# A change to a kernel

A Trainium2 kernel in raw Bass. Each change is traced through the code before it is run; then its result is given, and at the end why.

## The inputs

From the reference program:

~~~python
D_MODEL = 1024
BATCH = 1
SEQ = 512
DEPTH = 2
PLE_DIM = 256
N_EVEN = (DEPTH + 1) // 2
N_ODD = DEPTH // 2
A_WIDTH = D_MODEL // 2
A_GROUPS = 4
A_GROUP_DIM = A_WIDTH // A_GROUPS
A_CHUNK = 128
B_HEADS = 4
B_HEAD_DIM = (D_MODEL // 2) // B_HEADS
B_WIDTH = B_HEADS * B_HEAD_DIM
B_CONV = 4
B_CHUNK = 64
C_HEADS = 8
C_HEAD_DIM = D_MODEL // (2 * C_HEADS)
C_VALUE_DIM = 2 * C_HEAD_DIM
Q_BLOCK = 128
D_FF = 4 * D_MODEL
EVEN_IN = 2 * A_WIDTH + 4 * B_WIDTH + 2 * B_HEADS
NORM_EPS = 1e-6
RES_SCALE = 0.5
CHUNK = 64
CONV_DIM = D_MODEL // 2
CONV_WIDTH = 3
HG_HEADS = 4
HG_DK = 128
HG_DV = (D_MODEL // 2) // HG_HEADS
HG_FDIM = HG_HEADS * HG_DK
HG_WIDTH = HG_HEADS * HG_DV
SB_HEADS = 16
SB_HEAD_DIM = D_MODEL // SB_HEADS
SB_WIDTH = SB_HEADS * SB_HEAD_DIM
D_FF_2 = 4 * D_MODEL
N_EVEN_2 = (DEPTH + 1) // 2
N_ODD_2 = DEPTH // 2
AB_IN = 3 * CONV_DIM + 2 * HG_FDIM + 2 * HG_WIDTH
AB_MIX = CONV_DIM + HG_WIDTH
EPS = 1e-6
_drawn_inputs = setup_inputs
def setup_inputs(seed=0):
    out = dict(first_inputs(seed))
    for name, value in second_inputs(seed + 1).items():
        if name != "x":
            out[name + "_2"] = value
    return out
def setup_inputs(seed=0):
    import zlib
    import numpy as np
    out = dict(_drawn_inputs(seed))
    spreads = {}
    factors = {'gmlp_v_gain': 3.249,
     'attn_q_gain': 2.854,
     'attn_k_gain': 3.046,
     'ln_ple': 4.688,
     'norm_mix_2': 6.713,
     'norm_mlp_2': 46.01,
     'hg_norm_2': 200.0,
     'lb_logits_2': 8.0,
     'q_norm_2': 200.0,
     'k_norm_2': 200.0,
     'w_qkv_2': 8.0,
     'w_out_c_2': 8.0}
    for name, (base, spread) in spreads.items():
        noise = np.random.default_rng([zlib.crc32(name.encode()), seed]).standard_normal(out[name].shape)
        drawn = base * np.exp(spread * noise) if base else spread * noise
        out[name] = __import__('jax').numpy.asarray(drawn.astype(out[name].dtype))
    for name, factor in factors.items():
        out[name] = (out[name] * factor).astype(out[name].dtype)
    return out
~~~

## The kernel

This version passes the check below. Parts that the changes do not touch are left out, as marked.

~~~python
import math
from contextlib import ExitStack
import concourse.bass as bass
from concourse import mybir
F32 = mybir.dt.float32
F32R = mybir.dt.float32r
I32 = mybir.dt.int32
U32 = mybir.dt.uint32
ALU = mybir.AluOpType
ACT = mybir.ActivationFunctionType
AX_X = mybir.AxisListType.X
P = 128
T = 512
# ... lines 14 to 22 left out
class Steps:
    def __init__(self, sem, names, first=0):
        self.sem, self.names, self.n, self.first = sem, list(names), 0, first
        assert len(set(self.names)) == len(self.names)
    def __call__(self, name):
        assert self.names[self.n % len(self.names)] == name, (self.names[self.n % len(self.names)], name)
        self.n += 1
        return self.sem, 1
    def at(self, unit, name):
# ... lines 32 to 37 stand in the diff
    for name, count in [("ln_mix_e", ND), ("ln_mix_o", ND), ("ln_mlp", 2 * ND), ("ln_ple", 2 * ND),
                        ("gmlp_v_gain", 4), ("gdn_out_gain", 1), ("gdn_conv", 48), ("attn_sub_gain", 1),
                        ("attn_q_gain", 1), ("attn_k_gain", 1),
# ... lines 41 to 45 left out
        index[name] = at
        rows.append((name, at, count))
        at += count
    return rows, index, -(-at // P)
def program(nc: bass.Bass, dram, out, upto="end"):
    rows, col, n_tables = vector_rows()
    ctx = ExitStack()
    with ctx:
        def sb(name, shape, dt=F32):
            return ctx.enter_context(nc.sbuf_tensor(name, shape, dt))
        def sem(name):
            return ctx.enter_context(nc.semaphore(name))
        h = sb("h", [P, ND, T])
        x_hi = sb("x_hi", [P, ND, T], F32R)
        x_lo = sb("x_lo", [P, ND, T], F32R)
        m_hi = sb("m_hi", [P, ND, T], F32R)
        m_lo = sb("m_lo", [P, ND, T], F32R)
# ... lines 63 to 74 stand in the diff
        ident_r = sb("ident_r", [P, P], F32R)
        barred = sb("barred", [P, P], F32R)
        level = sb("level", [P, LEVELS, P])
        level0_low = sb("level0_low", [P, P])
        vt = sb("vt", [P, n_tables * P])
        idx = sb("idx", [P, P])
        small = sb("small", [P, 96])
        mod = sb("mod", [P, 96])
        mod_gain = sb("mod_gain", [P, 4 * ND])
        beta_nat = sb("beta_nat", [P, NT, 4])
        g_nat = sb("g_nat", [P, NT, 4])
        gc_nat = sb("gc_nat", [P, NT, 4])
# ... lines 87 to 105 left out
        class Phases:
            def __init__(self, eng, me):
                self.eng, self.me, self.n = eng, me, 0
# ... lines 109 to 153 left out
        arena_start = nc.sbuf_base
# ... lines 155 to 177 left out
        s_xor_t = take([P])
# ... lines 179 to 416 left out
        slot_mark, slot_marked = sb("slot_mark", [P, 2]), sem("slot_marked")
# ... lines 418 to 470 left out
        def cut_mlp(pool, i):
            for c in range(6):
# ... lines 473 to 479 left out
                pool.wait_ge(*std_cut(i, c, "hi"))
# ... lines 481 to 492 left out
        def dense(pe, q, j, hi, lo, rhs_ready=None, ks=range(ND), wide=False, apart=None, passed=None):
# ... lines 494 to 515 left out
        def dense_pair(pe, first, second, hi, lo, rhs_ready, wide=False, within=None, ahead=None, lag=3, within_at=5,
                       passed=None):
# ... lines 518 to 687 left out
        def ada_finish(v, layer):
# ... lines 689 to 693 left out
            nc.vector.tensor_tensor(shift_cut[:, layer, :, 1], shift, shift_cut[:, layer, :, 0].bitcast(F32), ALU.subtract
# ... lines 695 to 700 left out
        def link(ins):
            chain[0] += 1
            ins.then_inc(setup_dve, 1)
# ... lines 704 to 709 stand in the diff
            link(nc.vector.tensor_scalar(ident[:, :], idx[:, :], 0.0, None, ALU.is_equal))
            nc.vector.tensor_copy(small[:, 33:34], ones[:, 0:1]).then_inc(consts_ready, 1)
            link(nc.vector.tensor_scalar(upper[:, :], idx[:, :], 0.0, None, ALU.is_ge))
            link(nc.vector.tensor_scalar(upper_s[:, :], idx[:, :], 0.0, None, ALU.is_gt))
            link(nc.vector.tensor_copy(ident_r[:, :], ident[:, :]))
            nc.vector.tensor_copy(small[:, 33:34], ones[:, 0:1]).then_inc(consts_ready, 1)
            link(nc.vector.tensor_scalar(barred[:, :], upper[:, :], -BIG, None, ALU.mult))
            link(nc.vector.tensor_scalar(lower_s[:, :], idx[:, :], 0.0, None, ALU.is_lt))
# ... lines 718 to 726 left out
            for k in range(ND):
                v.wait_ge(first_hi, k + 1)
                nc.vector.scalar_tensor_tensor(out=x_lo[:, k, :], in0=ps[2 + k % 4][:, :], scalar=vt[:, k:k + 1],
                                               in1=x_hi[:, k, :].bitcast(F32), op0=ALU.mult, op1=ALU.subtract
                                               ).then_inc(first_lo, 1)
        def tables_vector(v):
# ... lines 733 to 741 left out
            nc.vector.tensor_tensor(gates_lo[:, :, :], gates_w[:, :, :], gates_hi[:, :, :].bitcast(F32), ALU.subtract
                                    ).then_inc(gates_split, 1)
# ... lines 744 to 750 stand in the diff
            for lv in range(LEVELS - 1, 0, -1):
                link(nc.vector.tensor_tensor(level[:, lv, :], level[:, lv, :], level[:, lv - 1, :], ALU.subtract))
# ... lines 753 to 756 left out
        def small_first(v):
# ... lines 758 to 760 left out
            nc.vector.tensor_copy(small[:, 34:35], ones[:, 0:1]).then_inc(for_act, 1)
# ... lines 762 to 766 left out
            nc.vector.tensor_copy(small[:, 35:36], ones[:, 0:1]).then_inc(for_act, 1)
# ... lines 768 to 780 left out
        norm_pe = Steps(sem("norm_pe"), ["sum"], first=1)
        norm_act = Steps(sem("norm_act"), [f"sq{k}" for k in range(ND)] + ["ln", "rstd"], first=1)
        norm_dve = Steps(sem("norm_dve"), [f"acc{k}" for k in range(1, ND - 2)], first=1)
        full_act = Steps(sem("full_act"), [f"hi{k}" for k in range(ND)])
        full_dve = Steps(sem("full_dve"), ["t0", "t1"] + sum(([f"lo{k}", f"t{k + 2}"] for k in range(6)), []) + ["lo6", "lo7"])
        raw_hi, raw_lo, raw_sum = sem("raw_hi"), sem("raw_lo"), sem("raw_sum")
        X, M = (x_hi, x_lo), (m_hi, m_lo)
        RAW_INTO = {1: X, 2: X, 3: M, 4: X, 5: X, 7: X, 9: X}
# ... lines 789 to 806 left out
        def shift_rows(pe, i):
            pe.wait_ge(shift_split, 2 * SHIFTED.index(i) + 2)
            for j in range(2):
                pe.wait_ge(*std_cut(SHIFTED.index(i) + 2, j))
# ... lines 811 to 816 left out
        def shift_turn(pe, i):
            pe.wait_ge(shift_kept, SHIFTED.index(i) + 1)
# ... lines 819 to 836 left out
        def raw_low(v, i, k):
            if i in RAW_INTO:
                hi, lo = RAW_INTO[i]
                v.wait_ge(raw_hi, ND * RAW.index(i) + k + 1)
# ... lines 841 to 848 left out
        def norm_add_last(v, i):
            if i in RAW_INTO:
# ... lines 851 to 856 left out
                v.wait_ge(raw_sum, 2 * RAW.index(i) + 1)
# ... lines 858 to 880 left out
        def norm_tensor(pe, i):
            if i in RAW_INTO:
                pe.wait_ge(raw_sum, 2 * RAW.index(i) + 2)
                nc.tensor.matmul(norm_bank(i)[:, :], ones[:, :], rb[:, 1, :], start=True, stop=True).then_inc(*norm_pe("sum"))
# ... lines 885 to 890 left out
            nc.tensor.matmul(norm_bank(i)[:, :], ones[:, :], sq[:, 0, :], start=False, stop=True).then_inc(*norm_pe("sum"))
            if i >= 6:
                idle_passes(14)
        def norm_root(act, i):
            act.wait_ge(*norm_pe.at(i, "sum"))
# ... lines 896 to 899 left out
        def norm_scalar(act, i):
            if i in SHIFTED:
                act.wait_ge(shift_rowed, SHIFTED.index(i) + 1)
                nc.scalar.activation(shift_row[:, :], ps[6][0:2, 0:2 * P], ACT.Copy).then_inc(shift_kept, 1)
# ... lines 904 to 910 left out
        def full(v, i, k, tiles):
            f = FULL.index(i)
            if k >= 3:
                v.wait_ge(*full_dve.at(f, f"lo{k - 3}"))
            nc.vector.scalar_tensor_tensor(out=full_tile(i, k, tiles), in0=h[:, k, :], scalar=norm_gain(i, k)[0], in1=rs[:, :],
                                           op0=ALU.mult, op1=ALU.mult).then_inc(*full_dve(f"t{k}"))
        def full_low(v, i, k, tiles):
            f = FULL.index(i)
            v.wait_ge(*full_act.at(f, f"hi{k}"))
            if i in SHIFTED:
                v.wait_ge(*raw_passed(i, k))
            nc.vector.scalar_tensor_tensor(out=x_lo[:, k, :], in0=full_tile(i, k, tiles), scalar=norm_gain(i, k)[1],
                                           in1=x_hi[:, k, :].bitcast(F32), op0=ALU.add,
                                           op1=ALU.subtract).then_inc(*full_dve(f"lo{k}"))
            if k + 2 < ND:
                full(v, i, k + 2, tiles)
        def full_high(act, i, k, tiles):
            act.wait_ge(*full_dve.at(FULL.index(i), f"t{k}"))
            if i in SHIFTED:
                act.wait_ge(*raw_passed(i, k))
            nc.scalar.activation(x_hi[:, k, :], full_tile(i, k, tiles), ACT.Identity,
                                 bias=norm_gain(i, k)[1]).then_inc(*full_act(f"hi{k}"))
        def norm_vector(v, i):
            if i in SHIFTED:
                v.wait_ge(shift_turned, SHIFTED.index(i) + 1)
# ... lines 936 to 973 left out
        def half_part(pe, name, half, n, places, mixed=None):
            q, j = quads[name] + half, n // 2
            bank = half_bank(name, half, n)
            hi, lo = M
# ... lines 978 to 1044 left out
        def mlp_tensor(pe, i, norm_before):
# ... lines 1046 to 1074 left out
            def product(hp, what, out, b_hi, b_lo, start=True, stop=True):
                n = place(hp, what)
                pe.wait_ge(*low_cut(i, hp, what))
                hi, lo = half_slot(w_hi, n), half_slot(w_lo, n)
# ... lines 1079 to 1096 left out
            def g_product(hp, c):
# ... lines 1098 to 1105 left out
                hi, lo = half_slot(w_hi, n), half_slot(w_lo, n)
# ... lines 1107 to 1171 left out
        def mlp_scalar(act, i, norm_before, next_norm):
            def std_mid(n):
                act.wait_ge(*std_at(i, f"free{n}"))
                if n >= 2:
                    act.wait_ge(*std_at(i, f"lo{n - 2}"))
                nc.scalar.activation(tt[:, n % 2, :], sq[:, n % 2, :], ACT.Square).then_inc(std_act, 1)
                act.wait_ge(*std_acted(i, "sq", n))
                nc.scalar.activation(m_hi[:, n, :], tt[:, n % 2, :], ACT.Copy).then_inc(std_act, 1)
            def t_high(p):
                act.wait_ge(*t_at(i, f"sum{8 * (p // 2) + 6 + p % 2}"))
                nc.scalar.activation(xt_hi[:, p, :], t_pair(p), ACT.Copy).then_inc(t_act, 1)
            def g_high(hp, c):
# ... lines 1184 to 1187 left out
                nc.scalar.activation(half_slot(w_hi, n), g_half(hp, c), ACT.Copy).then_inc(ml_hi, 1)
            def high(hp, what):
# ... lines 1190 to 1195 left out
                nc.scalar.activation(half_slot(w_hi, n), pair_block(hp, what), ACT.Copy).then_inc(ml_hi, 1)
            def snap(hp, what, dst):
# ... lines 1198 to 1200 left out
                nc.scalar.activation(dst, first_sum[:, FIRST], ACT.Copy).then_inc(ml_snap, 1)
            def pair_mid(hp, which):
# ... lines 1203 to 1208 left out
                act.wait_ge(*(pair_out(i, hp - 1, f"lo{which}") if hp > 1 else std_at(i, "lo5")))
                nc.scalar.activation(tt[:, which, :], sq[:, which, :], ACT.Square).then_inc(ml_act, 1)
                act.wait_ge(*pair_act(i, hp, f"sq{which}"))
                nc.scalar.activation(m_hi[:, mid_tile(hp) + which, :], tt[:, which, :], ACT.Copy).then_inc(ml_act, 1)
# ... lines 1213 to 1292 left out
        def mlp_vector(v, i, layer2, norm_before, next_norm):
            def std_out(n):
# ... lines 1295 to 1301 left out
                elif n < 2:
                    nc.vector.tensor_tensor(relu, bank[:, :], rs[:, :], ALU.mult).then_inc(first_scaled, 1)
                    v.wait_ge(first_scaled, 2 * SHIFTED.index(norm_before) + n + 1)
# ... lines 1305 to 1308 left out
            def std_rest(n):
                v.wait_ge(*std_acted(i, "hi", n))
                nc.vector.tensor_tensor(m_lo[:, n, :], tt[:, n % 2, :], m_hi[:, n, :].bitcast(F32), ALU.subtract
                                        ).then_inc(std_dve, 1)
            def t_sums(two):
# ... lines 1314 to 1317 left out
                for p in pairs:
# ... lines 1319 to 1321 left out
                    nc.vector.tensor_tensor(t[:, T1], t[:, T1], t[:, T3], ALU.subtract).then_inc(t_dve, 1)
                for p in pairs:
                    t = t_pair(p)
                    v.wait_ge(*t_at(i, f"sum{at + p % 2}"))
                    nc.vector.scalar_tensor_tensor(out=t[:, T2], in0=t[:, T2], scalar=shift(2 * p + 1), in1=t[:, T1],
                                                   op0=ALU.add, op1=ALU.subtract).then_inc(t_dve, 1)
                for p in pairs:
                    t = t_pair(p)
                    v.wait_ge(*t_at(i, f"sum{at + 2 + p % 2}"))
                    nc.vector.scalar_tensor_tensor(out=t[:, T4], in0=t[:, T4], scalar=shift(2 * p + 1), in1=t[:, T2],
                                                   op0=ALU.add, op1=ALU.subtract).then_inc(t_dve, 1)
                for p in pairs:
                    t = t_pair(p)
                    nc.vector.scalar_tensor_tensor(out=t[:, T3], in0=t[:, T2], scalar=shift(2 * p), in1=t[:, T3],
                                                   op0=ALU.subtract, op1=ALU.subtract).then_inc(t_dve, 1)
            def t_low(p):
                v.wait_ge(*t_acted(i, "hi", p))
# ... lines 1339 to 1589 left out
        def gmlp_tensor(pe):
            dense_pair(pe, *gmlp_chunks(0), x_hi, x_lo, normed(0), ahead=lambda k: y_turn(pe, k + 4) if k < 4 else None)
            for g in range(4):
# ... lines 1593 to 1603 left out
                nc.tensor.matmul(ps[2][:, :], ones[:, :], gm_v, start=True, stop=True).then_inc(*gmlp_pe("mean"))
# ... lines 1605 to 1608 left out
                nc.tensor.matmul(ps[3][:, :], ones[:, :], sq[:, 0, :], start=True, stop=True).then_inc(*gmlp_pe("var"))
# ... lines 1610 to 1625 left out
                pe.wait_ge(*gmlp_act.at(g, "nat"))
# ... lines 1627 to 1641 left out
        def gmlp_scalar(act):
# ... lines 1643 to 1652 left out
            def high(g):
                act.wait_ge(*gmlp_dve.at(g, "us"))
                nc.scalar.activation(m_hi[:, g, :], tt[:, 0, :], ACT.Copy).then_inc(gm_hi, 1)
            front(0)
            for g in range(4):
# ... lines 1658 to 1672 left out
                nc.scalar.activation(gm_nat.rearrange("p b t -> p (b t)"), ps[4][:, :], ACT.Copy).then_inc(*gmlp_act("nat"))
# ... lines 1674 to 1765 left out
        def gates_raw(act):
            act.wait_ge(*gates_pe.at(0, "logits"))
            nc.scalar.activation(ga_raw[0:8, :], ps[6][0:8, :], ACT.Copy).then_inc(*gates_act("raw"))
# ... lines 1769 to 1824 left out
        delta_out_act = Steps(sem("delta_out_act"), ["o_raw", "o_sq", "o_ln", "o_rs", "o_hi"])
# ... lines 1826 to 1833 left out
        def delta_rows(pe, u):
            pe.wait_ge(*dfront_dve.at(u, "gtri"))
            if u >= 2:
                pe.wait_ge(*delta_out_act.at(u - 2, "o_ln"))
# ... lines 1838 to 1842 left out
        def delta_k_sum(pe, u):
# ... lines 1844 to 1846 left out
            nc.tensor.matmul(ps[6][:, :], ones[:, :], sq[:, 1, :], start=True, stop=True).then_inc(*dfront_pe("k_sum"))
        def delta_q_sum(pe, u):
# ... lines 1849 to 1851 left out
            nc.tensor.matmul(ps[7][:, :], ones[:, :], sq[:, 0, :], start=True, stop=True).then_inc(*dfront_pe("q_sum"))
        def delta_summed(pe, u):
            pe.wait_ge(*delta_out_act.at(u, "o_sq"))
            nc.tensor.matmul(ps[3][:, :], ones[:, :], dl_w, start=True, stop=True).then_inc(delta_o_sum, 1)
# ... lines 1856 to 1967 left out
        def delta_z_raw(act, u):
            act.wait_ge(*done(quads["delta"] + u, 3))
            nc.scalar.activation(dl_z, ps[1][:, :], ACT.Copy).then_inc(bank_free[3], 1)
        def delta_scalar(act):
# ... lines 1972 to 1974 left out
            def o_high(u):
                act.wait_ge(*delta_out_dve.at(u, "o_g"))
                nc.scalar.activation(m_hi[:, 4 + u, :], tt[:, 0, :], ACT.Copy).then_inc(*delta_out_act("o_hi"))
            for u in range(4):
# ... lines 1979 to 1983 left out
                def taken(dst, bank, step, n=T):
                    act.wait_ge(*delta_pe.at(u, {"y": "turn"}.get(step[0], step[0]) + step[1:]))
                    nc.scalar.activation(dst, ps[bank][:, 0:n], ACT.Copy).then_inc(*delta_act(step))
# ... lines 1987 to 2026 left out
                nc.scalar.activation(dl_o, ps[2][:, :], ACT.Copy).then_inc(*delta_out_act("o_raw"))
                act.wait_ge(*delta_out_act.at(u, "o_raw"))
                nc.scalar.activation(dl_w, dl_o, ACT.Square).then_inc(*delta_out_act("o_sq"))
# ... lines 2030 to 2067 left out
        def delta_decays(v, u):
# ... lines 2069 to 2073 left out
            nc.vector.tensor_tensor(kdcol, blocks(ps[2][:, :])[:, :, P - 1:P].rearrange("p b o -> p (b o)"), gccol,
                                    ALU.subtract).then_inc(*dfront_dve("kd_arg"))
# ... lines 2076 to 2084 left out
        def delta_k_normal(v, u):
            v.wait_ge(*dfront_act.at(u, "k_rs"))
            nc.vector.tensor_tensor(dl_k, dl_k, rb[:, 1, :], ALU.mult).then_inc(*dfront_dve("k_n"))
        def delta_q_normal(v, u):
            v.wait_ge(*dfront_act.at(u, "q_rs"))
            nc.vector.scalar_tensor_tensor(out=dl_q, in0=dl_q, scalar=float(P) ** -0.5, in1=rb[:, 0, :],
                                           op0=ALU.mult, op1=ALU.mult).then_inc(*dfront_dve("q_n"))
        def delta_vector(v):
            def gated(u):
                v.wait_ge(*delta_out_act.at(u, "o_rs"))
# ... lines 2095 to 2099 left out
            def rest(u):
                v.wait_ge(*delta_out_act.at(u, "o_hi"))
                nc.vector.tensor_tensor(m_lo[:, 4 + u, :], tt[:, 0, :], m_hi[:, 4 + u, :].bitcast(F32),
                                        ALU.subtract).then_inc(*delta_out_dve("o_lo"))
            for u in range(4):
# ... lines 2105 to 2116 left out
                nc.vector.tensor_tensor(dl_at, ps[4][:, :], dl_dtb, ALU.mult).then_inc(*delta_dve("at"))
# ... lines 2118 to 2171 left out
                for b in range(3):
# ... lines 2173 to 2183 left out
                    nc.vector.tensor_tensor(dl_vn[:, s], dl_u[:, s], ps[4][:, s], ALU.subtract
# ... lines 2185 to 2192 left out
        OUT_BESIDE = {(6, 2): ([(0, range(0, 2))], [(0, range(2, 4))]), (6, 3): ([(1, range(0, 2))], [(1, range(2, 4))]),
                      (7, 0): ([(2, range(4))], [(3, range(4))]), (7, 1): ([(4, range(0, 2))], [(4, range(2, 4))]),
                      (7, 2): ([(5, range(0, 2))], [(5, range(2, 4))]), (7, 3): ([(6, range(4))], [(7, range(4))])}
# ... lines 2196 to 2207 stand in the diff
                return quads[self.quad] + n // 4, n % 4
            def from_raw(self, x, w):
                return self.raw and x != "v" and w < 2
            def part(self, pe, x, w, ks):
                if w >= 8:
                    return
                n = QKV_ORDER.index((x, w))
                q, j = self.chunk(x, w)
                hi, lo = M if self.from_raw(x, w) else X
# ... lines 2217 to 2219 left out
                for k in ks:
                    if self.raw and (x, w) == ("v", 0):
                        pe.wait_ge(*full_dve.at(FULL.index(3), f"lo{k}"))
# ... lines 2223 to 2236 left out
                            (("q", u + 2, range(6, 8)), ("k", u + 2, range(0, 3))),
                            (("k", u + 2, range(3, 6)), ("k", u + 2, range(6, 8))))[i][half]
                self.part(pe, x, w, ks)
# ... lines 2240 to 2260 stand in the diff
                    pe.wait_ge(*self.k_rooted.at(w + 1, "k_ln"))
                else:
# ... lines 2263 to 2269 left out
            def taken(self, act, x, w, buf):
# ... lines 2271 to 2273 left out
                nc.scalar.activation(buf, bank[:, :], ACT.Copy).then_inc(bank_free[j % 4], 1)
# ... lines 2275 to 2280 left out
            def squared(self, act, x, w):
                if w >= 8:
                    return
                buf, root, c = (self.q[w % 2], self.q_rooted, 0) if x == "q" else (self.k[w % 2], self.k_rooted, 1)
                if not self.from_raw(x, w):
# ... lines 2286 to 2291 stand in the diff
                act.wait_ge(self.q_summed, w + 1)
                rsqrt(act, self.q_rooted, w, "q", bank[:, :], rb[:, 0, :], tt[:, 1, :], 1.0 / 64)
            def k_root(self, act, w, bank):
                if w >= 8:
                    return
                act.wait_ge(self.k_summed, w + 1)
                rsqrt(act, self.k_rooted, w, "k", bank[:, :], rb[:, 1, :], tt[:, 2, :], 1.0 / 64)
            def v_natural(self, act, w):
                act.wait_ge(self.v_turned, w + 1)
                nc.scalar.activation(self.nat, self.v_bank(w)[:, :], ACT.Copy).then_inc(self.v_nat, 1)
            def q_normal(self, v, w, gain):
                v.wait_ge(*self.q_rooted.at(w, "q_rs"))
                nc.vector.scalar_tensor_tensor(out=self.q[w % 2], in0=self.q[w % 2], scalar=gain, in1=rb[:, 0, :],
                                               op0=ALU.mult, op1=ALU.mult).then_inc(self.q_n, 1)
            def k_normal(self, v, w, gain):
                v.wait_ge(*self.k_rooted.at(w, "k_rs"))
# ... lines 2308 to 2318 left out
        at_q, at_k = [take([T]) for _ in range(2)], [take([T]) for _ in range(2)]
        at_v, at_nat = take([T]), take([T])
        at_pr = [take([2, T]) for _ in range(3)]
# ... lines 2322 to 2332 stand in the diff
            return at_small[:, c:c + 2]
        def at_bank(u):
            return ps[1] if u < 7 else ps[7]
        def attn_constants():
# ... lines 2337 to 2339 left out
            link(last)
            link(nc.vector.tensor_scalar(at_o, at_bias, 0.0, BIG, ALU.is_lt, ALU.mult))
# ... lines 2342 to 2349 stand in the diff
                if g >= N_ITEMS:
                    return
# ... lines 2352 to 2357 left out
                for r in range(2):
                    half = slice(64 * r, 64 * r + 64)
                    last = nc.tensor.matmul(pair[g % 3][:, r, 0:n], at_q[u % 2][half, b * P:(b + 1) * P],
                                            at_k[u % 2][half, 0:n], start=True, stop=True)
                last.then_inc(at_z, 1)
            def values(u):
                pe.wait_ge(at_kept, NT * u + NT)
                pe.wait_ge(f.v_nat, u + 1)
                if u + 2 < 8:
                    pe.wait_ge(*f.q_rooted.at(u + 2, "q_ln"))
# ... lines 2368 to 2380 left out
            for g in range(N_ITEMS):
# ... lines 2382 to 2392 left out
                if (u, i) == (7, 1):
                    pe.wait_ge(*half_added("out_o", 0, 3))
# ... lines 2395 to 2403 left out
        def attn_scalar(act):
            f = at_front
            def exps(g):
# ... lines 2407 to 2410 left out
                for r in range(2):
                    nc.scalar.activation(at_pr[g % 3][:, r, 0:n], at_pr[g % 3][:, r, 0:n], ACT.Exp,
                                         bias=at_col(g, "max")[:, r:r + 1], accum_out=at_col(g, "sum")[:, r:r + 1]
                                         ).then_inc(at_exp, 1)
            def raw(u):
                act.wait_ge(at_pv, u + 1)
# ... lines 2417 to 2422 stand in the diff
            def o_high(u):
                act.wait_ge(at_o_t, u + 1)
                nc.scalar.activation(m_hi[:, u, :], tt[:, 0, :], ACT.Copy).then_inc(at_o_hi, 1)
# ... lines 2426 to 2442 left out
            for g in range(N_ITEMS):
                u, i, b, n = item(g)
                if i == 0 and u:
                    raw(u - 1)
                if i == 1:
# ... lines 2448 to 2460 stand in the diff
                    o_root(6, ps[1])
                if i == 0:
                    if 0 < u < 7:
                        o_root(u - 1, ps[1])
                    if u < 7:
                        f.taken(act, "v", u, at_v)
                if (u, i) == (6, 1):
# ... lines 2468 to 2473 stand in the diff
        def attn_vector(v):
            f = at_front
            k_gain = vt[:, col["attn_k_gain"]:col["attn_k_gain"] + 1]
            def maxima(g):
# ... lines 2478 to 2484 left out
                nc.vector.scalar_tensor_tensor(out=sloped, in0=at_dist[:, T - n:T].unsqueeze(1).to_broadcast([P, 2, n]),
                                               scalar=0.5 ** (u + 1), in1=pair[g % 3][:, :, 0:n], op0=ALU.mult,
# ... lines 2487 to 2492 stand in the diff
                                               op1=ALU.mult).then_inc(at_o_t, 1)
            def rest(u):
                v.wait_ge(at_o_hi, u + 1)
                nc.vector.tensor_tensor(m_lo[:, u, :], tt[:, 0, :], m_hi[:, u, :].bitcast(F32), ALU.subtract
# ... lines 2497 to 2516 left out
            for g in range(N_ITEMS):
# ... lines 2518 to 2520 left out
                nc.vector.reciprocal(at_col(g, "inv"), at_col(g, "sum")).then_inc(*at_share("inv"))
# ... lines 2522 to 2524 left out
                v.wait_ge(*at_share.at(g, "p0"))
                nc.vector.scalar_tensor_tensor(out=p0, in0=p1, scalar=at_col(g, "lam")[:, 1:2], in1=p0, op0=ALU.mult,
# ... lines 2527 to 2533 stand in the diff
                    turned_o(u - 1)
                if i == 1 and u < 7:
# ... lines 2536 to 2541 stand in the diff
            rest(7)
        arena_at[0] = 0
        st_q, st_k = [take([T]) for _ in range(2)], [take([T]) for _ in range(2)]
        st_v, st_nat = take([T]), take([T])
# ... lines 2546 to 2552 stand in the diff
        st_seen = at_dist
        st_item = Steps(sem("st_item"), ["sp", "sum", "open", "lw"])
# ... lines 2555 to 2557 left out
        def stick_tensor(pe):
            f = st_front
# ... lines 2560 to 2573 left out
            def values(u):
                pe.wait_ge(st_kept, NT * u + NT)
                pe.wait_ge(f.v_nat, u + 1)
                if u + 2 < 8:
                    pe.wait_ge(*f.q_rooted.at(u + 2, "q_ln"))
# ... lines 2579 to 2615 left out
        def stick_scalar(act):
# ... lines 2617 to 2636 left out
            def mixed(u):
                act.wait_ge(st_pv, u + 1)
                nc.scalar.activation(m_hi[:, u, :], pv_bank(u)[:, :], ACT.Copy).then_inc(st_hi, 1)
# ... lines 2640 to 2648 left out
            for g in range(N_ITEMS):
# ... lines 2650 to 2654 left out
                    mixed(u - 1)
                if i == 1:
                    f.k_root(act, u + 1, ps[1])
# ... lines 2658 to 2663 stand in the diff
                    f.q_root(act, u + 2, ps[1])
                soft(g + 2, g if i in (1, 3) else None)
                if (u, i) == (7, 1):
                    f.v_natural(act, 7)
                if i == 0:
                    kept(g)
                if i == 0 and u < 7:
                    f.taken(act, "v", u, st_v)
                if (u, i) == (6, 1):
# ... lines 2673 to 2678 stand in the diff
            k_gain = vt[:, col["k_norm_2"]:col["k_norm_2"] + 1]
            def rest(u):
                v.wait_ge(st_hi, u + 1)
                nc.vector.tensor_tensor(m_lo[:, u, :], pv_bank(u)[:, :], m_hi[:, u, :].bitcast(F32), ALU.subtract
# ... lines 2683 to 2687 left out
            for g in range(N_ITEMS):
# ... lines 2689 to 2699 left out
                last.then_inc(*st_item("sum"))
                for n_out in out_ends(*divmod(g - 1, NT), 1):
                    add_half(v, "out_c", 0, n_out, gate_col(1, 0, n_out))
                if i == 1 and 0 < u < 7:
# ... lines 2704 to 2711 stand in the diff
                nc.vector.tensor_tensor(buf[:, :, n - P:n], buf[:, :, n - P:n],
                                        barred[:, :].bitcast(F32).unsqueeze(1).to_broadcast([P, 2, P]), ALU.add
                                        ).then_inc(*st_item("lw"))
                if (u, i) == (7, 0):
                    rest(6)
                for n_out in out_ends(u, i, 0):
                    add_half(v, "out_c", 0, n_out, gate_col(1, 0, n_out))
            add_half(v, "out_c", 0, 7, gate_col(1, 0, 7))
# ... lines 2720 to 2726 left out
        conv_act = Steps(sem("conv_act"), ["hi"])
        conv_dve = Steps(sem("conv_dve"), ["y0", "y1", "y2", "t", "lo"])
# ... lines 2729 to 2736 left out
        hout_act = Steps(sem("hout_act"), ["o_raw", "o_sq", "o_ln", "o_rs", "o_hi"])
# ... lines 2738 to 2753 left out
        def hgrn_summed(pe, u):
            pe.wait_ge(*hout_act.at(u, "o_sq"))
            nc.tensor.matmul(ps[6][:, :], ones[:, :], sq[:, 0, :], start=True, stop=True).then_inc(hout_sum, 1)
        def hgrn_tensor(pe):
# ... lines 2758 to 2796 left out
            for u in range(4):
                def beside(l):
                    first, n = HGRN_BESIDE[l]
                    for d in range(first, first + n, 2):
                        if u < 3:
                            x = "fgqv"[d // 8]
                            if x == "q" and u:
                                pe.wait_ge(*hout_act.at(u - 1, "o_ln"))
# ... lines 2805 to 2835 left out
                if u:
                    pe.wait_ge(*hout_act.at(u - 1, "o_raw"))
# ... lines 2838 to 2846 left out
        def hgrn_scalar(act):
            def conv(n):
                if n:
                    act.wait_ge(*conv_dve.at(n - 1, "t"))
                for c, buf in enumerate((cv_b, cv_c)):
                    q, j = conv_chunk(n, c)
                    act.wait_ge(*done(q, j))
                    nc.scalar.activation(buf, ps[j % 2][:, :], ACT.Copy).then_inc(bank_free[j], 1)
            def conv_high(n):
                act.wait_ge(*conv_dve.at(n, "t"))
                nc.scalar.activation(m_hi[:, n, :], tt[:, 0, :], ACT.Copy).then_inc(*conv_act("hi"))
# ... lines 2858 to 2870 left out
            def plain(u, x, buf):
                q, j = hgrn_chunk(u, x)
                act.wait_ge(*done(q, j))
                nc.scalar.activation(buf, hgrn_bank(u, x)[:, :], ACT.Copy).then_inc(bank_free[j], 1)
# ... lines 2875 to 2884 left out
            def o_high(u):
                act.wait_ge(*hout_dve.at(u, "o_g"))
                nc.scalar.activation(m_hi[:, 4 + u, :], tt[:, 0, :], ACT.Copy).then_inc(*hout_act("o_hi"))
# ... lines 2888 to 2897 left out
            for u in range(4):
# ... lines 2899 to 2907 left out
                nc.scalar.activation(hg_vn, ps[7][:, :], ACT.Copy).then_inc(*hgrn_act("vn"))
                decay(u, 4)
                act.wait_ge(*hgrn_pe.at(u, "k_turn"))
                nc.scalar.activation(hg_kn, ps[5][:, :], ACT.Copy).then_inc(*hgrn_act("kn"))
# ... lines 2912 to 2923 left out
                nc.scalar.activation(hg_o, ps[2][:, :], ACT.Copy).then_inc(*hout_act("o_raw"))
                act.wait_ge(*hout_act.at(u, "o_raw"))
                nc.scalar.activation(sq[:, 0, :], hg_o, ACT.Square).then_inc(*hout_act("o_sq"))
            o_root(3)
            o_high(3)
        def hgrn_vector(v):
            link(nc.vector.memset(hg_reset, 1.0))
            link(nc.vector.memset(blocks(hg_reset)[:, :, 0:1], 0.0))
            def conv(n):
# ... lines 2933 to 2947 left out
                v.wait_ge(*conv_act.at(n, "hi"))
                nc.vector.tensor_tensor(m_lo[:, n, :], tt[:, 0, :], m_hi[:, n, :].bitcast(F32), ALU.subtract
                                        ).then_inc(*conv_dve("lo"))
# ... lines 2951 to 2998 left out
            def gated(u):
                v.wait_ge(*hout_act.at(u, "o_rs"))
# ... lines 3001 to 3239 left out
~~~

## The check

Each version is built for the chip and then run in the instruction-level simulator with its race detector on. The run must end, and the outputs must be finite and agree with the reference within bounds. A version can fail by a data race, a semaphore race, a deadlock, NaN or inf, wrong values, a read of memory that it has not written, or a refusal by the build. The simulator fills memory that was never written with NaN and refuses most reads of bytes that still belong to an earlier tile.

## Change 1, to the kernel above

~~~diff
--- before.py
+++ after.py
@@ -32,6 +32,16 @@
         return self.sem, (unit - self.first) * len(self.names) + self.names.index(name) + 1
     def before(self, unit):
         return self.sem, unit * len(self.names)
+class Chain:
+    def __init__(self, sem, names, short_names, short):
+        self.sem, self.names, self.short_names, self.short = sem, list(names), list(short_names), set(short)
+    def __call__(self, name):
+        assert name in self.names
+        return self.sem, 1
+    def at(self, unit, name):
+        def names(u):
+            return self.short_names if u in self.short else self.names
+        return self.sem, sum(len(names(u)) for u in range(unit)) + names(unit).index(name) + 1
 def vector_rows():
     rows, at = [], 0
     index = {}
@@ -63,12 +73,16 @@
         w_raw = sb("w_raw", [P, 4, ND, P])
         w_hi = sb("w_hi", [P, 4, ND, P], F32R)
         w_lo = sb("w_lo", [P, 4, ND, P], F32R)
+        sq_start = nc.sbuf_base
         sq = sb("sq", [P, 2, T])
+        sq_rest = nc.alloc_sbuf_tensor_at("sq_rest", [P, 2, T], F32R, offset=sq_start)
         rb = sb("rb", [P, 2, T])
         tt = sb("tt", [P, 3, T])
         ident = sb("ident", [P, P])
-        ones = sb("ones", [P, P])
-        ones64 = sb("ones64", [P, P])
+        ones_r = sb("ones_r", [P, P], F32R)
+        ones = ones_r[:, :].bitcast(F32)
+        ones64_r = sb("ones64_r", [P, P], F32R)
+        ones64 = ones64_r[:, :].bitcast(F32)
         upper = sb("upper", [P, P])
         upper_s = sb("upper_s", [P, P])
         lower_s = sb("lower_s", [P, P])
@@ -704,6 +718,7 @@
             nc.vector.wait_ge(setup_dve, chain[0])
         def setup_vector(v):
             link(nc.vector.memset(ones[:, :], 1.0))
+            link(nc.vector.tensor_copy(ones_r[:, :], ones[:, :]))
             link(nc.vector.memset(small[:, :], 0.0))
             link(nc.vector.memset(eps_col, EPS))
             v.wait_ge(iota_done, 3)
@@ -744,7 +759,7 @@
         def level_masks(v):
             link(nc.vector.tensor_tensor(t_idx, s_idx, t_idx, ALU.bitwise_xor))
             link(nc.vector.tensor_copy(s_xor_t, t_idx))
-            link(nc.vector.tensor_scalar(ones64[:, :], s_xor_t, 64.0, None, ALU.is_lt))
+            link(nc.vector.tensor_scalar(ones64_r[:, :], s_xor_t, 64.0, None, ALU.is_lt))
             for lv in range(LEVELS):
                 link(nc.vector.tensor_scalar(level[:, lv, :], s_xor_t, float(2 ** (lv + 1)), None, ALU.is_lt))
         def level_rings(v):
@@ -2196,12 +2211,13 @@
         def out_ends(u, i, place):
             return [n for n, ks in OUT_BESIDE.get((u, i), ([], []))[place] if ks[-1] == 3]
         class Front:
-            def __init__(self, name, out, q, k, v, nat):
+            def __init__(self, name, out, q, k, v, nat, sq_hi):
+                self.sq_hi = sq_hi
                 self.out, self.raw = out, name == "attn"
                 self.quad, self.q, self.k, self.v, self.nat = name, q, k, v, nat
                 self.q_summed, self.k_summed, self.v_turned = (sem(f"{name}_{x}") for x in ("q_sum", "k_sum", "v_turn"))
-                self.q_rooted = Steps(sem(f"{name}_q_root"), ["sq", "q_ln", "q_rs"])
-                self.k_rooted = Steps(sem(f"{name}_k_root"), ["sq", "k_ln", "k_rs"])
+                self.q_rooted = Chain(sem(f"{name}_q_root"), ["sq", "hi", "lo", "q_ln", "q_rs"], ["sq", "q_ln", "q_rs"], range(2))
+                self.k_rooted = Chain(sem(f"{name}_k_root"), ["sq", "hi", "lo", "k_ln", "k_rs"], ["sq", "k_ln", "k_rs"], range(2))
                 self.v_nat, self.q_n, self.k_n = (sem(f"{name}_{x}") for x in ("v_nat", "q_n", "k_n"))
             def chunk(self, x, w):
                 n = QKV_ORDER.index((x, w))
@@ -2240,21 +2256,29 @@
             def q_sum(self, pe, w, bank):
                 if w >= 8:
                     return
-                pe.wait_ge(*self.q_rooted.at(w, "sq"))
+                pe.wait_ge(*self.q_rooted.at(w, "sq" if w < 2 else "lo"))
                 if w == 1:
                     pe.wait_ge(*freed(*self.chunk("k", 0)))
                 if w > 1:
                     pe.wait_ge(self.v_nat, w - 1)
-                nc.tensor.matmul(bank[:, :], ones64[:, :], sq[:, 0, :], start=True, stop=True).then_inc(self.q_summed, 1)
+                if w < 2:
+                    nc.tensor.matmul(bank[:, :], ones64[:, :], sq[:, 0, :], start=True, stop=True).then_inc(self.q_summed, 1)
+                    return
+                nc.tensor.matmul(bank[:, :], ones64_r[:, :], self.sq_hi[0], start=True, stop=False)
+                nc.tensor.matmul(bank[:, :], ones64_r[:, :], sq_rest[:, 0, :], start=False, stop=True).then_inc(self.q_summed, 1)
             def k_sum(self, pe, w, bank, bank_read=None):
                 if w >= 8:
                     return
-                pe.wait_ge(*self.k_rooted.at(w, "sq"))
+                pe.wait_ge(*self.k_rooted.at(w, "sq" if w < 2 else "lo"))
                 if w == 1:
                     pe.wait_ge(*self.q_rooted.at(1, "q_ln"))
                 if w > 1:
                     pe.wait_ge(*bank_read)
-                nc.tensor.matmul(bank[:, :], ones64[:, :], sq[:, 1, :], start=True, stop=True).then_inc(self.k_summed, 1)
+                if w < 2:
+                    nc.tensor.matmul(bank[:, :], ones64[:, :], sq[:, 1, :], start=True, stop=True).then_inc(self.k_summed, 1)
+                    return
+                nc.tensor.matmul(bank[:, :], ones64_r[:, :], self.sq_hi[1], start=True, stop=False)
+                nc.tensor.matmul(bank[:, :], ones64_r[:, :], sq_rest[:, 1, :], start=False, stop=True).then_inc(self.k_summed, 1)
             def v_turn(self, pe, w, bank_read):
                 pe.wait_ge(*freed(*self.chunk("v", w)))
                 if w < 7:
@@ -2286,6 +2310,19 @@
                     self.taken(act, x, w, buf)
                 act.wait_ge(*freed(*self.chunk(x, w)))
                 nc.scalar.activation(sq[:, c, :], buf, ACT.Square).then_inc(*root("sq"))
+            def square_high(self, act, x, w):
+                if w < 2 or w >= 8:
+                    return
+                root, c = (self.q_rooted, 0) if x == "q" else (self.k_rooted, 1)
+                act.wait_ge(*root.at(w, "sq"))
+                nc.scalar.activation(self.sq_hi[c], sq[:, c, :], ACT.Copy).then_inc(*root("hi"))
+            def square_rest(self, v, x, w):
+                if w < 2 or w >= 8:
+                    return
+                root, c = (self.q_rooted, 0) if x == "q" else (self.k_rooted, 1)
+                v.wait_ge(*root.at(w, "hi"))
+                nc.vector.tensor_tensor(sq_rest[:, c, :], sq[:, c, :], self.sq_hi[c].bitcast(F32), ALU.subtract
+                                        ).then_inc(*root("lo"))
             def q_root(self, act, w, bank):
                 if w >= 8:
                     return
@@ -2322,11 +2359,13 @@
         at_w = take([NT, T])
         at_bias, at_o, at_sq, at_rb, at_ln = take([T]), take([T]), take([T]), take([T]), take([T])
         at_small = take([4 * 8])
-        at_front = Front("attn", "out_o", at_q, at_k, at_v, at_nat)
+        at_sq_hi = nc.alloc_sbuf_tensor_at("at_sq_hi", [P, 2, T], F32R, offset=arena_start + 4 * 22 * T)
+        at_sq_rest = nc.alloc_sbuf_tensor_at("at_sq_rest", [P, T], F32R, offset=arena_start + 4 * 18 * T)
+        at_front = Front("attn", "out_o", at_q, at_k, at_v, at_nat, [at_sq_hi[:, c, :] for c in range(2)])
         at_z, at_turn, at_pv, at_o_summed = sem("at_z"), sem("at_turn"), sem("at_pv"), sem("at_o_sum")
         at_max, at_exp, at_kept, at_sloped = sem("at_max"), sem("at_exp"), sem("at_kept"), sem("at_sloped")
         at_share = Steps(sem("at_share"), ["inv", "lam", "p0", "diff"])
-        at_mix = Steps(sem("at_mix"), ["o_raw", "o_sq", "o_ln", "o_rs"])
+        at_mix = Chain(sem("at_mix"), ["o_raw", "o_sq", "hi", "lo", "o_ln", "o_rs"], ["o_raw", "o_sq", "o_ln", "o_rs"], [7])
         at_o_t, at_o_hi, at_o_lo = sem("at_o_t"), sem("at_o_hi"), sem("at_o_lo")
         def at_col(g, what):
             c = 8 * (g % 4) + 2 * ("max", "sum", "inv", "lam").index(what)
@@ -2342,8 +2381,13 @@
             link(nc.vector.tensor_tensor(at_bias, at_bias, at_o, ALU.add))
             link(nc.vector.tensor_scalar(at_dist, at_bias, -1.0, None, ALU.mult))
         def attn_summed(pe, u, bank):
-            pe.wait_ge(*at_mix.at(u, "o_sq"))
-            nc.tensor.matmul(bank[:, :], ones[:, :], at_sq, start=True, stop=True).then_inc(at_o_summed, 1)
+            if u == 7:
+                pe.wait_ge(*at_mix.at(u, "o_sq"))
+                nc.tensor.matmul(bank[:, :], ones[:, :], at_sq, start=True, stop=True).then_inc(at_o_summed, 1)
+                return
+            pe.wait_ge(*at_mix.at(u, "lo"))
+            nc.tensor.matmul(bank[:, :], ones_r[:, :], m_hi[:, 7, :], start=True, stop=False)
+            nc.tensor.matmul(bank[:, :], ones_r[:, :], at_sq_rest[:, :], start=False, stop=True).then_inc(at_o_summed, 1)
         def attn_tensor(pe):
             f = at_front
             def scores(g):
@@ -2417,6 +2461,9 @@
                 nc.scalar.activation(at_o, at_bank(u)[:, :], ACT.Copy).then_inc(*at_mix("o_raw"))
                 act.wait_ge(*at_mix.at(u, "o_raw"))
                 nc.scalar.activation(at_sq, at_o, ACT.Square).then_inc(*at_mix("o_sq"))
+                if u < 7:
+                    act.wait_ge(*at_mix.at(u, "o_sq"))
+                    nc.scalar.activation(m_hi[:, 7, :], at_sq, ACT.Copy).then_inc(*at_mix("hi"))
             def o_root(u, bank):
                 act.wait_ge(at_o_summed, u + 1)
                 rsqrt(act, at_mix, u, "o", bank[:, :], at_rb, at_ln, 1.0 / P)
@@ -2448,13 +2495,15 @@
                     f.k_root(act, u + 1, ps[1])
                 if i == 2:
                     f.squared(act, "q", u + 2)
-                    f.v_natural(act, u)
                 if i == 3:
                     f.q_root(act, u + 2, ps[1])
                 exps(g + 1)
                 act.wait_ge(at_turn, g + 1)
                 nc.scalar.activation(at_w[:, 0:b + 1, b * P:(b + 1) * P],
                                      pair[g % 3][:, 0, 0:n].rearrange("p (k t) -> p k t", t=P), ACT.Copy).then_inc(at_kept, 1)
+                if i == 2:
+                    f.square_high(act, "q", u + 2)
+                    f.v_natural(act, u)
                 if i == (2 if u == 7 else 1) and u:
                     o_high(u - 1)
                 if (u, i) == (7, 1):
@@ -2468,6 +2517,7 @@
                     f.taken(act, "v", 7, sq[:, 0, :])
                 if i == 3:
                     f.squared(act, "k", u + 2)
+                    f.square_high(act, "k", u + 2)
             raw(7)
             o_root(7, ps[6])
             o_high(7)
@@ -2487,6 +2537,10 @@
                                                op1=ALU.add).then_inc(at_sloped, 1)
                 v.wait_ge(at_sloped, g + 1)
                 nc.vector.tensor_reduce(at_col(g, "max"), sloped, AX_X, ALU.max, negate=True).then_inc(at_max, 1)
+            def o_square_rest(u):
+                v.wait_ge(*at_mix.at(u, "hi"))
+                nc.vector.tensor_tensor(at_sq_rest[:, :], at_sq, m_hi[:, 7, :].bitcast(F32), ALU.subtract
+                                        ).then_inc(*at_mix("lo"))
             def turned_o(u):
                 v.wait_ge(*at_mix.at(u, "o_rs"))
                 nc.vector.scalar_tensor_tensor(out=tt[:, 0, :], in0=at_o, scalar=sub_gain, in1=at_rb, op0=ALU.mult,
@@ -2527,7 +2581,11 @@
                                                op1=ALU.add).then_inc(*at_share("diff"))
                 for n_out in out_ends(u, i, 0):
                     add_half(v, "out_o", 0, n_out, 1.0)
+                if i == 0:
+                    f.square_rest(v, "k", u + 1)
                 maxima(g + 2)
+                if i == 0 and u:
+                    o_square_rest(u - 1)
                 if i == 0 and u < 7:
                     f.q_normal(v, u + 1, q_gain_o)
                 if i == (2 if u == 7 else 1) and u:
@@ -2536,6 +2594,8 @@
                     f.k_normal(v, u + 1, k_gain)
                 if i == (3 if u == 7 else 2) and u:
                     rest(u - 1)
+                if i == 2:
+                    f.square_rest(v, "q", u + 2)
                 for n_out in out_ends(u, i, 1):
                     add_half(v, "out_o", 0, n_out, 1.0)
             turned_o(7)
@@ -2546,7 +2606,7 @@
         st_log = [take([2, T]) for _ in range(3)]
         st_sp, st_sum = take([2, T]), take([2, T])
         st_w = take([2 * NT, T]).rearrange("p (r k) t -> p r k t", r=2)
-        st_front = Front("stick", "out_c", st_q, st_k, st_v, st_nat)
+        st_front = Front("stick", "out_c", st_q, st_k, st_v, st_nat, [m_hi[:, 7, :], m_lo[:, 7, :]])
         st_z, st_turn, st_pv = sem("st_z"), sem("st_turn"), sem("st_pv")
         st_soft = Steps(sem("st_soft"), ["abs", "exp", "ln"])
         st_weight, st_kept, st_hi = sem("st_weight"), sem("st_kept"), sem("st_hi")
@@ -2658,6 +2718,7 @@
                 if i == 2:
                     f.squared(act, "q", u + 2)
                     kept(g)
+                    f.square_high(act, "q", u + 2)
                     if u < 7:
                         f.v_natural(act, u)
                 if i == 3:
@@ -2673,6 +2734,7 @@
                     f.taken(act, "v", 7, sq[:, 0, :])
                 if i == 3:
                     f.squared(act, "k", u + 2)
+                    f.square_high(act, "k", u + 2)
             mixed(7)
         def stick_vector(v):
             f = st_front
@@ -2704,8 +2766,12 @@
                     rest(u - 1)
                 if i == 1 and u < 7:
                     f.q_normal(v, u + 1, q_gain_s)
+                if i == 1:
+                    f.square_rest(v, "k", u + 1)
                 if i == 2 and u < 7:
                     f.k_normal(v, u + 1, k_gain)
+                if i == 3:
+                    f.square_rest(v, "q", u + 2)
                 v.wait_ge(*st_item.at(g, "sum"))
                 nc.vector.tensor_tensor(buf, z, total, ALU.subtract).then_inc(*st_item("open"))
                 v.wait_ge(*st_item.at(g, "open"))
~~~

### Trace

1. Hunks in order.
 - `Chain`: a counter whose units may have a short step list.
 - `sq_rest` is F32R over the bytes of `sq`; `ones` and `ones64` become F32 views of `ones_r` and `ones64_r`.
 - `setup_vector`: one more link, a copy of `ones` onto itself as F32R.
 - `level_masks`: `ones64_r` is written as F32R.
 - `Front`: takes `sq_hi`; `q_rooted` and `k_rooted` are Chains, 3 steps for w<2, 5 after.
 - `q_sum`, `k_sum`: two F32R matmuls for w>=2.
 - `square_high` (ScalarE) and `square_rest` (VectorE) are new.
 - Attention buffers: `at_sq_hi` at unit 22 of the arena, `at_sq_rest` at unit 18; `at_mix` is a Chain, short at 7.
 - `attn_summed`: split for u<7, high part in `m_hi[:, 7, :]`.
 - `attn_scalar`: `hi` in `raw`; `v_natural` moves behind the `at_kept` copy; `square_high` added.
 - `attn_vector`: `o_square_rest` and `square_rest` added.
 - Stick: `sq_hi` is `m_hi[:, 7, :]` and `m_lo[:, 7, :]`; calls added on both engines.

2. Chain numbers. For `q_rooted`, w=0 gives sq 1, q_ln 2, q_rs 3; w=1 gives 4, 5, 6; w=2 gives sq 7, hi 8, lo 9, q_ln 10, q_rs 11; w=7 ends at 6+30=36. For `at_mix`, u=0 gives o_raw 1, o_sq 2, hi 3, lo 4, o_ln 5, o_rs 6; u=7 starts after 42: o_raw 43, o_sq 44, o_ln 45, o_rs 46. Increments issued for u=7: `if u < 7` skips hi, and `o_square_rest(u - 1)` is never called for unit 7, so lo is skipped too: four. They match.

3. Two engines now increment one semaphore: can a wait be met by the wrong one? hi waits for sq, lo waits for hi, PE waits for lo, and ln waits for `q_summed`, which PE raises afterwards. Only one increment can be outstanding across engines. The same holds for `at_mix`: o_root waits for `at_o_summed`. Closed.

4. Units interleaving. k of w=u+2 is squared at (u,3), and `k_root(u+2)` runs at (u+1,1), before the next k square at (u+1,3). q of w=u+2 is squared at (u,2) and rooted at (u,3). Each chain runs one unit at a time.

5. Arena places. Attention takes q 0-1, k 2-3, v 4, nat 5, `at_pr` 6-11, `at_w` 12-15 (NT=4), bias 16, o 17, sq 18, rb 19, ln 20, `at_small` 32 words from 21. Unit 18 is exactly `at_sq`, so `at_sq_rest` is written in place; units 22-23 lie past `at_small`. Does the arena reach 24? Stick takes 4+2+6+4+8=24 units, so it does. `st_seen = at_dist` is used beside those stick tiles, so `at_dist` should not lie in 0-23. No collision shows.

6. In-place subtraction. `square_rest` reads `sq[:, c, :]` and writes the same start through `sq_rest`, same step. It is a two-source tensor_tensor; the Trainium skill's VectorE page gives that operation no 2-port mode, so the half-split hazard of overlapping operands does not arise, and exact coincidence is not a shift. Closed.

7. Who writes `sq` next? `squared` for w+1 on ScalarE. ScalarE has by then waited in `q_root` for `q_summed`, which PE raises on its second matmul, after the wait for lo. So the VectorE write and the PE read are both past. The first matmul of the pair, reading `sq_hi`, has no increment of its own, but matmuls complete in program order (the Trainium skill, TensorE page). The same argument protects `sq_hi`. `taken(act, "v", 7, sq[:, 0, :])` at u=6 follows `q_root(7)` at (5,3).

8. `m_hi[:, 7, :]` in attention. M is also the moving operand of raw q and k for w<2. First write is `raw(0)` at (1,0). Are those reads over? ScalarE passed `k_root(1)` at (0,1), which needs `k_summed` 2, hence sq of k 1, hence `freed` of its chunk; q 1 is rooted earlier as well. Closed. Rewrite by `raw(1)` follows `o_root(0)` of (1,0), which waits for PE; `raw(6)` follows `o_root(5)`. `o_high(7)` follows `o_root(6)`. Output blocks beside (6,2) to (7,3) use ks 0-3 of half 0, so tile 7 is not read as mixer output yet.

9. `m_hi[:, 7, :]` and `m_lo[:, 7, :]` in stick. High parts are written for w=2..7, that is u=0..5; `mixed(7)` writes the tile after the loop and `rest` of 7 later still. The previous MLP's reads lie behind the residual and the norm that feed q and k. Closed.

10. First writes. `ones` is memset, then copied as F32R, each linked with a wait. `ones64_r` is written in `level_masks` as an F32R output, like `ident_r`. `sq_hi` is F32R and read by VectorE through bitcast. Both matmul operands are F32R of 128x128 and 128x512, one bank, start then stop. Legal by the printed forms. Extra allocation is aliased, so no space grows.

11. Deadlock, k in attention: `square_rest(k,u+1)` at (u,0) waits for hi from the end of ScalarE (u-1,3). That trip needs the turn of g-1, which follows VectorE's diff of g-1, already done. PE's `k_sum` then waits for VectorE at (u,0) before `maxima(g+2)`; that point needs only exps(g), issued at ScalarE trip g-1. No cycle on printed lines.

12. Deadlock, o: `o_square_rest(u-1)` comes after `maxima(g+2)` at (u,0), which needs scores(g+2) from PE. If PE issued `attn_summed(u-1)` before scores(g+2), a cycle would form. The PE loop body is left out. ScalarE consumes the sum only after its `at_kept` copy of that trip, which is compatible with PE summing after scores and turn.

13. Deadlock, q: lo of q u+2 comes at the end of VectorE (u,2), after `maxima(g+2)`; `q_root` is at ScalarE (u,3). `v_natural(u)` now sits behind the wait `at_turn, g + 1`. A PE `q_sum(u+2)` placed before the turn of (u,2) would hang, since it waits for `v_nat` u+1. Its place is again left out; after the turn, or at the head of (u,3), it runs. Scores of (u+1,0) need `k_normal(u+1)`, issued at (u,1), so `maxima(g+2)` can finish. `nat` is rewritten only after `raw(u-1)` waited for `at_pv`. Closed for data, open for placement.

14. Stick. k: hi at the end of (u-1,3), lo at (u,1) after `rest(u-1)` and `q_normal(u+1)`; these need ScalarE (u,0) and (u-1,3). ScalarE waits in `k_root` at the start of (u,1); VectorE's sum of g needs soft(g), issued at ScalarE trip g-2. q: hi at (u,2), lo at (u,3), while ScalarE waits in `q_root(u+2)` at (u,3); the same spacing holds. No printed cycle.

15. Values. hi plus rest keeps the square to well beyond one F32R rounding, and ones and the 64-block mask are exact. Means stay accurate.

16. Weighing. Data order, semaphore counts, addresses and dtypes close. The riskiest new access is the rewriting of `m_hi[:, 7, :]` in `raw`, closed by `act.wait_ge(at_o_summed, u + 1)` in `o_root`. The remaining risk is a hang from unseen PE placement of the sums; moving `v_natural` together with the high copy fits a PE order that sums after the turn. A pass is forecast.

Verdict before the run: it passes the check (chance of passing: 75 in 100).

### Result

The version passed the check.

## Why change 1 passed

A near version read memory that it had not written, or went out of bounds:

~~~text
RuntimeError: Attempt to read data for sbuf tensor ones (id: 19) accessed memory that's potentially conflicting with
  - ones_r_50 (line 84, 
~~~

From that version to this one:

~~~diff
--- before.py
+++ after.py
@@ -80,10 +80,8 @@
         tt = sb("tt", [P, 3, T])
         ident = sb("ident", [P, P])
-        ones_start = nc.sbuf_base
-        ones = sb("ones", [P, P])
-        ones_r = nc.alloc_sbuf_tensor_at("ones_r", [P, P], F32R, offset=ones_start)
-        ones64_start = nc.sbuf_base
-        ones64 = sb("ones64", [P, P])
-        ones64_r = nc.alloc_sbuf_tensor_at("ones64_r", [P, P], F32R, offset=ones64_start)
+        ones_r = sb("ones_r", [P, P], F32R)
+        ones = ones_r[:, :].bitcast(F32)
+        ones64_r = sb("ones64_r", [P, P], F32R)
+        ones64 = ones64_r[:, :].bitcast(F32)
         upper = sb("upper", [P, P])
         upper_s = sb("upper_s", [P, P])
@@ -762,6 +760,5 @@
             link(nc.vector.tensor_tensor(t_idx, s_idx, t_idx, ALU.bitwise_xor))
             link(nc.vector.tensor_copy(s_xor_t, t_idx))
-            link(nc.vector.tensor_scalar(ones64[:, :], s_xor_t, 64.0, None, ALU.is_lt))
-            link(nc.vector.tensor_copy(ones64_r[:, :], ones64[:, :]))
+            link(nc.vector.tensor_scalar(ones64_r[:, :], s_xor_t, 64.0, None, ALU.is_lt))
             for lv in range(LEVELS):
                 link(nc.vector.tensor_scalar(level[:, lv, :], s_xor_t, float(2 ** (lv + 1)), None, ALU.is_lt))
~~~

The place most exposed is the second, F32R name for bytes that are also read as F32. `ones` is filled by `memset(ones[:, :], 1.0)`, then `tensor_copy(ones_r[:, :], ones[:, :])` writes the same bytes. Later code still reads `ones`, for example `tensor_copy(small[:, 33:34], ones[:, 0:1])` and the FP32 matmuls. What keeps this right is `ones = ones_r[:, :].bitcast(F32)`: one tensor with two views.

The near version made `ones_r` a separate tensor with `alloc_sbuf_tensor_at(... offset=ones_start)`. After the copy the bytes belonged to `ones_r`, and a read under `ones` was refused: "accessed memory that's potentially conflicting with - ones_r_50". The message names the two tensors but not the reading instruction; it is likely the first read after the copy. `ones64` was built the same way and is still read as F32 for w<2; that it would fail too is not run.

The rule, from the message and the stated check, is that the simulator refuses most reads through one tensor of bytes last written through another. `sq_rest` and `at_sq_rest` remain separate tensors over `sq` and `at_sq`, and pass because `square_rest` or `o_square_rest` reads the old name before that write. The sum reads the new name, and the next `ACT.Square` rewrites the old name before it is read again; for `sq[:, 1, :]` after the last k, `std_out(1)` of the next MLP rewrites it. For `sq[:, 0, :]`, `taken` of v 7 does the same.

On a chip. No chip run of this version is shown, and a pass in the simulator leaves that open.

The trace in hindsight. The forecast was right. Recounted: `q_rooted` ends at 6+30=36, `at_mix` reaches 42 before u=7, and stick takes 24 units.

Step 10 comes nearest to the deciding place, with "`ones` is memset, then copied as F32R", but it closes on order and dtype and never asks under which tensor the bytes are read afterwards. Steps 5 to 7 treat the in-place `sq_rest` and `at_sq_rest` by address and order only. Step 16 therefore names another access as riskiest.

Steps 12 and 13 rested on the left-out PE loop, and step 5 partly on left-out arena lines, among them the place of `at_dist`. The pass settles, for the simulator, the placement of the sums and of `v_natural`, and the absence of an arena conflict.

To carry over. When a change gives SBUF bytes a second dtype, check whether the new name is a bitcast of one tensor or a second tensor at the same offset. For a second tensor, follow every read after its first write and confirm that the name being read was the last one written.
